# A change to a kernel

A Trainium2 kernel in raw Bass. Each change is traced through the code before it is run; then its result is given, and at the end why.

## The inputs

From the reference program:

~~~python
D_MODEL = 1024
BATCH = 1
SEQ = 1024
DEPTH = 1
DEC_BATCH = 8
DEC_SEQ = 1
PAST_LEN = 2048
PAGE_SIZE = 128
RW_HEADS = 8
RW_HEAD = 64
RW_WIDTH = RW_HEADS * RW_HEAD
DECAY_LORA = 64
AAA_LORA = 64
GATE_LORA = 128
RW_COLS = 3 * RW_WIDTH + DECAY_LORA + AAA_LORA + GATE_LORA
RW_GN_EPS = 1e-5 * RW_HEAD * RW_HEAD
DA_HEADS = 4
DA_QK = 64
DA_V = 2 * DA_QK
DA_QK_WIDTH = 2 * DA_HEADS * DA_QK
DA_V_WIDTH = DA_HEADS * DA_V
DA_COLS = 2 * DA_QK_WIDTH + DA_V_WIDTH
GATE_COLS = 2 * D_MODEL
IN_COLS = RW_COLS + DA_COLS + GATE_COLS
D_FF = 128 * ((8 * D_MODEL // 3 + 127) // 128)
ROPE_THETA = 10000.0
Q_BLOCK = 128
NORM_EPS = 1e-6
F32 = jnp.float32
kernel_name = "rwkv7_diffattn_macaron_hybrid_step"
~~~

The reference program's inputs, by name, type and shape:

~~~text
x_prompt: float32 [1, 1024, 1024]
x_sample: float32 [8, 1, 1024]
cache_k: float32 [1, 160, 128, 8, 64]
cache_v: float32 [1, 160, 128, 4, 128]
state_wkv: float32 [1, 8, 8, 64, 64]
state_shift: float32 [1, 8, 1792]
page_table: int32 [8, 16]
ffn1_norm: float32 [1, 1024]
ffn1_up: float32 [1, 1024, 5632]
ffn1_down: float32 [1, 2816, 1024]
mix_norm: float32 [1, 1024]
w_in: float32 [1, 1024, 5376]
gate_bias: float32 [1, 2048]
rw_mu: float32 [1, 1792]
rw_w0: float32 [1, 512]
rw_w2: float32 [1, 64, 512]
rw_a0: float32 [1, 512]
rw_a2: float32 [1, 64, 512]
rw_g2: float32 [1, 128, 512]
rw_k_k: float32 [1, 512]
rw_k_a: float32 [1, 512]
rw_r_k: float32 [1, 8, 64]
rw_ln_w: float32 [1, 512]
rw_ln_b: float32 [1, 512]
da_lq1: float32 [1, 64]
da_lk1: float32 [1, 64]
da_lq2: float32 [1, 64]
da_lk2: float32 [1, 64]
da_subln: float32 [1, 512]
w_proj_a: float32 [1, 512, 1024]
w_proj_b: float32 [1, 512, 1024]
w_out: float32 [1, 1024, 1024]
ffn2_norm: float32 [1, 1024]
ffn2_up: float32 [1, 1024, 5632]
ffn2_down: float32 [1, 2816, 1024]
final_norm: float32 [1024]
~~~

## The kernel

This version passes the check below. Parts that the changes do not touch are left out, as marked.

~~~python
import concourse.bass as bass
from concourse import mybir
from concourse.alu_op_type import AluOpType as ALU
from contextlib import ExitStack
import math
import numpy as np
F32 = mybir.dt.float32
F32R = mybir.dt.float32r
I32 = mybir.dt.int32
ACT = mybir.ActivationFunctionType
AX = mybir.AxisListType.X
ds = bass.ds
P = 128
D = 1024
KT = D // P
NP = 1024
NS = 8
NT = NP + NS
# ... lines 19 to 23 left out
RW_COLS = 3 * RW + 256
ZT = RW_COLS // P
HP = 4
QT0, VT0, GT0 = ZT, ZT + 2 * HP, ZT + 3 * HP
GT = 2 * KT
C = 64
NC = NP // C
PAGES = 16
PAGE = 128
N_PHYS = 160
# ... lines 34 to 36 left out
SCALE = 64 ** -0.5
# ... lines 38 to 57 left out
def shape_constants():
# ... lines 59 to 78 left out
    inv = (np.float32(10000.0) ** (-np.arange(32, dtype=np.float32) / np.float32(32))).astype(np.float32)
    ang = (pos[None, :] * inv[r % 32][:, None]).astype(np.float32)
    sign = np.where(r % 64 < 32, 1.0, -1.0).astype(np.float32)[:, None]
    rot = np.stack([np.cos(ang), np.sin(ang) * sign], 1).astype(np.float32)
    fresh = np.broadcast_to((np.arange(NP) % C != 0).astype(np.float32), (P, NP)).copy()
    return table, rot, fresh
# ... lines 85 to 104 stand in the diff
     ("ld_made", HP), ("ck_bt", NC), ("state_new", HP), ("y_var", HP)],
    [("ck_kt", NC),
     ("bonus_prod", HP), ("merged", KT)],
    [("ck_rt", NC)],
    [("pre_done", HP), ("y_final", HP)],
    [("ck_x", NC), ("ya_split", HP)],
    [("w_ready", 32), ("ck_aak", 2 * NC)],
    [("w_hi_moved", 16), ("ck_ar", 2 * NC)],
]
PRIMED = {
# ... lines 115 to 121 stand in the diff
        super().__init__()
        self.nc, self.ctx, self.base = nc, ctx, {}
        for line in LINES:
# ... lines 125 to 133 left out
    def make(self, name):
        return self.ctx.enter_context(self.nc.semaphore("s_" + name))
# ... lines 136 to 138 left out
    def at(self, name, n):
        return self[name], n + self.base.get(name, 0)
def build(nc, A):
    ctx = ExitStack()
    with ctx:
        ev = Events(nc, ctx)
        base = (nc.sbuf_base + 63) // 64 * 64
        TILE = NT * 4
        place = [base]
        def at(name, cols, offset=None, dt=F32):
            if offset is None:
                offset = place[0]
                place[0] = (place[0] + cols * 4 + 31) // 32 * 32
            return nc.alloc_sbuf_tensor_at(name, [P, cols], dt, offset=offset)
# ... lines 153 to 157 left out
        def tiles(name, first, n, dt=F32):
            return at(name, n * NT, arena + first * TILE, dt)[:, :].rearrange("p (k n) -> p k n", n=NT)
        def cols(name, first, n):
            return at(name, n, arena + first * TILE)[:, :]
        T = at("tmp", 2 * NT)[:, :].rearrange("p (s n) -> p s n", n=NT)
        rstd = at("rstd", NT)[:, :]
# ... lines 164 to 167 left out
        vsam = at("v_sample", HP * NS)[:, :].rearrange("p (h b) -> p h b", b=NS)
        small = at("small", 64)[:, :]
        idle = at("idle", 4)[:, :]
        wsam = at("decay_sample", HP * NS)[:, :].rearrange("p (h b) -> p h b", b=NS)
        ptab = nc.alloc_sbuf_tensor_at("pages", [1, NS * PAGES], I32, offset=place[0])
        place[0] += NS * PAGES * 4
        assert place[0] <= nc.sbuf_usable_end, (place[0], nc.sbuf_usable_end)
        def K(name, n=None):
            width = n or dict(CONST_COLS)[name]
            return const[:, CONST_AT[name]:CONST_AT[name] + width]
        def param(name, i=0, n=1):
            return par[:, ROW[name] + i:ROW[name] + i + n]
        X = tiles("x_res", 0, KT)
        H = [tiles("h_hi", 8, KT, F32R), tiles("h_lo", 16, KT, F32R)]
# ... lines 182 to 185 left out
        Q = tiles("q_rot", 0, HP)
        Kr = tiles("k_rot", 4, HP)
        Vt = tiles("v_feat", 24, HP)
        rot = tiles("rotary", 28, 2)
        Vtok = cols("v_tok", 30, 8 * 512).rearrange("p (t n) -> p t n", n=512)
# ... lines 191 to 203 stand in the diff
        Z = tiles("z_mix", 24, ZT)
        Rf, Kf, Vf = Z[:, 0:4], Z[:, 4:8], Z[:, 8:12]
        CUM = tiles("cum_y", 4, HP)
        KKn = tiles("kk", 16, HP)
# ... lines 208 to 214 left out
        def work(n, two=False):
# ... lines 216 to 228 left out
        Yd, T1d, Ud, Sd = [h4(work(512)) for _ in range(4)]
        bd_last = used[0]
        btok, ktok = h4(work(512)), h4(work(512))
        vts, Ys = h4(T[:, 1, 0:256]), h4(T[:, 1, 256:512])
# ... lines 233 to 239 stand in the diff
        wfin = cols("wkv_out", 14, HP * 64).rearrange("p (h n) -> p h n", h=HP)
        zrow = cols("z_rows", 14, P)
        G2 = cols("lora_g2b", 15, 512)
        YA = [tiles("ya_hi", 16, HP, F32R), tiles("ya_lo", 20, HP, F32R)]
# ... lines 244 to 249 left out
        PS = ctx.enter_context(nc.psum_tensor("ps", [P, 8, 512], F32))
        PSf = PS[:, :, :].rearrange("p a n -> p (a n)")
# ... lines 252 to 259 left out
        w_in = A["w_in"][0]
        wsrc = {n: A[n][0].rearrange("(k p) n -> p k n", p=P)
                for n in ("ffn1_up", "ffn1_down", "ffn2_up", "ffn2_down", "w_in", "w_proj_a", "w_proj_b", "w_out")}
        ck = A["cache_k"].rearrange("l n t m d -> (l n) t (m d)")
        cv = A["cache_v"].rearrange("l n t h d -> (l n) t (h d)")
        GROUPS = [(0, 8), (8, 8), (16, 6)]
        PAIRS_FFN = FT + len(GROUPS) * KT // 2
        AT_QK = PAIRS_FFN
        AT_V = AT_QK + HP
        AT_GATES = AT_V + HP // 2
        AT_Z = AT_GATES + GT // 2
        AT_MERGE = AT_Z + ZT // 2
        AT_OUT = AT_MERGE + KT // 2
        AT_FFN2 = AT_OUT + KT // 2
        def loop(eng, n, body, end=False):
# ... lines 275 to 281 left out
        def bc(a, n):
            return a.broadcast_to([a.shape[0], a.shape[1], n])
        def over_heads(a):
            return a.unsqueeze(1).broadcast_to([a.shape[0], HP, a.shape[1]])
        halves = (slice(0, 64), slice(64, 128))
        def settle(eng):
            if eng is nc.scalar:
                nc.scalar.activation(idle[:, 0:1], idle[:, 1:2], ACT.Copy)
# ... lines 290 to 295 stand in the diff
        @block.sync
        def _(sp):
            def load_unit(s, c, src, nk=KT, second=None):
                sp.wait_ge(*ev.at(f"w_split{s}", c))
                h = HP
                sp.dma_start(stg[s][:, 0:h, :], src[:, 0:h]).then_inc(ev[f"w_loaded{s}"], 16)
                sp.dma_start(stg[s][:, h:nk, :], src[:, h:nk] if second is None else second)\
                    .then_inc(ev[f"w_loaded{s}"], 16)
            sp.dma_start(const, A["const_table"]).then_inc(ev["params_loaded"], 16)
# ... lines 305 to 330 left out
            def w_loads(first, name, tile, n):
                with sp.Fori(0, n // 2) as i:
                    for s in range(2):
# ... lines 334 to 371 stand in the diff
                              second=wsrc["w_proj_b"][:, :, ds((i * 2 + s) * P, P)])
            w_loads(AT_OUT, "w_out", 0, KT)
            ffn_loads(AT_FFN2, "ffn2_up", "ffn2_down")
        @block.gpsimd
        def _(pool):
            pool.wait_ge(*ev.at("h_ready", 2 * KT))
            pool.dma_start(x_save.rearrange("k p n -> p k n"), X).then_inc(ev["x_saved"], 16)
            pool.dma_start(rot, A["const_rotary"]).then_inc(ev["rotary_loaded"], 16)
            with pool.Fori(0, GT // 2) as i:
                for s in range(2):
                    pool.wait_ge(*ev.at(f"psum_free{s}", i + (AT_GATES + 1)))
# ... lines 383 to 400 left out
            pool.dma_start(A["shift_sample"][0].rearrange("b (m p) -> (b m) p", p=P), zrow[ZT:9 * ZT, :])\
                .then_inc(ev["z_stored"], 16)
            pool.wait_ge(*ev.at("ck_zeroed", 1))
            with pool.Fori(0, NC) as c:
# ... lines 405 to 410 left out
                for q in halves:
                    nc.gpsimd.tensor_copy(vtd[q, :, q], Vf[q, :, ds(c * C, C)]).then_inc(ev["ck_diag"], 1)
                    pool.drain()
            pool.wait_ge(*ev.at("wkv_made", 2))
# ... lines 415 to 425 stand in the diff
            with pool.Fori(0, KT // 2) as i:
                for s in range(2):
                    pool.wait_ge(*ev.at(f"psum_free{s}", i + AT_MERGE))
# ... lines 429 to 434 left out
            pool.dma_start(X, x_save.rearrange("k p n -> p k n")).then_inc(ev["x_back"], 16)
            for t in range(9):
                pool.wait_ge(*ev.at(f"y_moved{t % 2}", t // 2 + 1))
# ... lines 438 to 444 stand in the diff
            ev.prime(act, "scalar")
            sc = nc.scalar
            def split(s, c):
                act.wait_ge(*ev.at(f"w_loaded{s}", (c + 1) * 32))
                act.wait_ge(*ev.at(f"unit_done{s}", c))
                sc.activation(whi[s], stg[s], ACT.Copy).then_inc(ev[f"w_high{s}"], 1)
            for k in range(1, KT, 2):
                act.wait_ge(*ev.at("x_trans", k + 1))
                sc.activation(X[:, k, :], PSf[:, 1536:1536 + NT], ACT.Copy).then_inc(ev["x_moved1"], 1)
# ... lines 454 to 495 left out
            def values(i, end):
                for s in range(2):
# ... lines 498 to 500 left out
                    sc.activation(flat(Vt[:, ds(i * 2 + s, 1), :]).rearrange("p (c n) -> p c n", c=NCH), dense[s],
                                  ACT.Copy).then_inc(ev[f"psum_free{s}"], 1)
            loop(act, HP // 2, values)
            def gates(i, end):
                for s in range(2):
                    if s == 0 or not end:
                        split(1 - s, i + (AT_GATES + s))
                    act.wait_ge(*ev.at(f"unit_done{s}", i + (AT_GATES + 1)))
                    act.wait_ge(*ev.at(f"gate_saved{s}", 16 * i))
# ... lines 510 to 519 stand in the diff
                if t >= 2:
                    act.wait_ge(*ev.at(f"k_stored{t % 2}", 16 * (t // 2)))
                sc.activation(kout[t % 2][0:n, :], PS[0:n, 2 + t % 2, :], ACT.Copy).then_inc(ev["k_tok_made"], 1)
# ... lines 523 to 528 stand in the diff
                act.wait_ge(*ev.at("neg_max", step + 1))
                if step >= 2:
                    act.wait_ge(*ev.at("o_done", step - 1))
                for m in range(2):
                    sc.activation(pr[:, s, m, 0:n], PSf[:, m * 1024:m * 1024 + n], ACT.Exp,
                                  bias=small[:, 16 + 4 * s + m:17 + 4 * s + m], scale=SCALE,
                                  accum_out=small[:, 18 + 4 * s + m:19 + 4 * s + m]).then_inc(ev["probs_made"], 1)
                act.wait_ge(*ev.at("w_trans_lo", step + 1))
# ... lines 537 to 551 stand in the diff
                    act.wait_ge(*ev.at("o_mean", h - 1))
                sc.activation(T[:, h % 2, :], Q[:, h, :], ACT.Square).then_inc(ev["o_sq"], 1)
                act.wait_ge(*ev.at("o_mean", h + 1))
                sc.activation(rstd, rstd, ACT.Sqrt).then_inc(ev["o_root"], 1)
# ... lines 556 to 580 left out
            with act.Fori(0, NC) as c:
# ... lines 582 to 603 left out
                sc.activation(Ud[q, :, q], ps4(5)[q], ACT.Copy).then_inc(ev["ck_u_act"], 1)
                act.wait_ge(*ev.at("ck_y", c + 1))
                settle(nc.scalar)
                sc.activation(CUM[:, :, ds(c * C, C)], ps4(6), ACT.Copy).then_inc(ev["ck_y_out"], 1)
            for h in range(HP):
                act.wait_ge(*ev.at("y_centred", h + 1))
                sc.activation(T[:, 1, :], T[:, 0, :], ACT.Square).then_inc(ev["y_sq"], 1)
                act.wait_ge(*ev.at("y_var", h + 1))
                sc.activation(rstd, rstd, ACT.Sqrt).then_inc(ev["y_root"], 1)
# ... lines 613 to 619 stand in the diff
            split(0, AT_MERGE)
            def merge(i, end):
                for s in range(2):
                    split(1 - s, i + (AT_MERGE + s))
                    act.wait_ge(*ev.at("merge_full", i * 2 + (s + 1)))
                    settle(nc.scalar)
                    sc.activation(flat(M[0][:, ds(i * 2 + s, 1), :]), T[:, 0, :], ACT.Copy).then_inc(ev["merge_high"], 1)
# ... lines 627 to 640 left out
        def _(dve):
            ev.prime(dve, "vector")
            v = nc.vector
            def in_turn(instruction):
                dve.drain()
# ... lines 646 to 650 left out
            in_turn(v.tensor_copy(par, PS[:, 7, 0:NROWS]).then_inc(ev["par_moved"], 1))
            in_turn(v.tensor_copy(zshift, PS[:, 7, P:P + NS * ZT].rearrange("p (b m) -> p b m", m=ZT)).then_inc(ev["par_moved"], 1))
# ... lines 653 to 658 left out
                in_turn(v.tensor_copy(X[:, k, :], PSf[:, 0:NT]).then_inc(ev["x_moved0"], 1))
# ... lines 660 to 716 left out
            def qk(dst, pair):
                def rope(i, end):
                    for s in range(2):
                        split(1 - s, i + (AT_QK + pair + s))
                        dve.wait_ge(*ev.at(f"unit_done{s}", i + (AT_QK + pair + 1)))
# ... lines 722 to 726 left out
                        dve.wait_ge(*ev.at(f"psum_free{s}", i + (AT_QK + pair + 1)))
                        in_turn(v.tensor_tensor(o, o, T[:, s, :], ALU.add).then_inc(ev["rope_done"], 1))
                loop(dve, HP // 2, rope, False)
            qk(Q, 0)
            qk(Kr, HP // 2)
            def values(i, end):
# ... lines 733 to 743 stand in the diff
                n = P if t < 8 else NS
# ... lines 745 to 794 stand in the diff
            def pages(a):
                return a.rearrange("p (b m) -> p b m", b=NS).unsqueeze(2).broadcast_to([P, NS, PAGES, 2 * HP])
            in_turn(v.tensor_tensor(VIEW_SC, VIEW_SC, pages(smax), ALU.subtract).then_inc(ev["s_shifted"], 1))
            in_turn(v.tensor_tensor(sself, sself, smax, ALU.subtract).then_inc(ev["s_shifted"], 1))
            dve.wait_ge(*ev.at("s_exp", 2))
            in_turn(v.tensor_reduce(smx, SC.rearrange("p (b g m) -> p b m g", b=NS, g=PAGES), AX, ALU.add)\
                .then_inc(ev["s_sum_part"], 1))
            dve.wait_ge(*ev.at("s_sum", 1))
# ... lines 803 to 807 left out
            in_turn(v.tensor_tensor(sexp, sexp, ssum, ALU.mult))
            two = SC.rearrange("p (n a) -> p a n", a=2)
            in_turn(v.tensor_tensor(Wp, two[:, 0], two[:, 1], ALU.subtract).then_inc(ev["s_weights"], 1))
# ... lines 811 to 824 stand in the diff
                dve.wait_ge(*ev.at("o_root", h + 1))
                in_turn(v.reciprocal(rstd, rstd))
                in_turn(v.scalar_tensor_tensor(Q[:, h, :], Q[:, h, :], param("da_subln", h), rstd, ALU.mult, ALU.mult)\
# ... lines 828 to 837 left out
                    in_turn(v.tensor_copy(zlast[:, :, ds(m, 1)], z[:, NP - 1:NT].unsqueeze(2)).then_inc(ev["z_last"], 1))
# ... lines 839 to 846 left out
            in_turn(v.tensor_copy(zrow[0:9 * ZT, :], PS[0:9 * ZT, 7, 0:P]).then_inc(ev["z_rows_made"], 1))
# ... lines 848 to 874 left out
            with dve.Fori(0, NC) as c:
# ... lines 876 to 919 left out
                in_turn(v.tensor_tensor(Ss, Ss, ps4(7), ALU.add))
                in_turn(v.tensor_tensor(Ss, Ss, bc(Pb[:, :, 64:65], 64), ALU.mult))
                in_turn(v.tensor_copy(Sd[0:64, :, 0:64], Ss[0:64]))
                in_turn(v.tensor_copy(Sd[64:128, :, 64:128], Ss[64:128]).then_inc(ev["ck_state"], 1))
# ... lines 924 to 930 stand in the diff
                                    vec.unsqueeze(2).broadcast_to([P, NS, 64]), ALU.mult).then_inc(ev["row_diag"], 1))
                dve.wait_ge(*ev.at("rows_made", h + 1))
                row = [PS[:, n, :].rearrange("p (b j) -> p b j", b=NS) for n in range(5)]
# ... lines 934 to 1007 left out
        def _(pe):
            ev.prime(pe, "tensor")
            mm = nc.tensor.matmul
# ... lines 1011 to 1017 left out
            def unit(s, c, R, nk=KT):
                pe.wait_ge(*ev.at(f"w_split{s}", c + 1))
                pe.wait_ge(*ev.at(f"psum_free{s}", c))
                product(s, R, nk, 0, s).then_inc(ev[f"unit_done{s}"], 1)
# ... lines 1022 to 1026 left out
            nc.tensor.transpose(PS[:, 7, 0:NROWS], prow[0:NROWS, :], K("ident")[0:NROWS, 0:NROWS])
            nc.tensor.transpose(PS[:, 7, P:P + NS * ZT], srow[0:NS * ZT, :], K("ident")[0:NS * ZT, 0:NS * ZT])\
                .then_inc(ev["par_trans"], 1)
            pe.wait_ge(*ev.at("x_loaded", 16 * 9))
            for k in range(KT):
                base = 1536 * (k % 2)
# ... lines 1033 to 1035 left out
                    nc.tensor.transpose(PSf[:, base + t * P:base + (t + 1) * P], xin[:, t, k * P:(k + 1) * P], K("ident"))
                nc.tensor.transpose(PSf[:, base + NP:base + NT], xin[0:NS, 8, k * P:(k + 1) * P], K("ident")[0:NS, 0:NS])\
# ... lines 1038 to 1062 left out
            pe.wait_ge(*ev.at("h_ready", 2 * KT))
            def units(first, n, R):
                def body(i, end):
# ... lines 1066 to 1072 stand in the diff
            pe.wait_ge(*ev.at("psum_free0", AT_Z))
            pe.wait_ge(*ev.at("psum_free1", AT_Z))
            pe.wait_ge(*ev.at("rope_done", 2 * HP))
            for t in range(9):
                n = P if t < 8 else NS
                if t >= 2:
                    pe.wait_ge(*ev.at("v_tok_made", t - 1))
                    pe.wait_ge(*ev.at("k_tok_made", t - 1))
                for h in range(HP):
                    last = nc.tensor.transpose(PS[0:n, t % 2, h * P:(h + 1) * P], Vt[:, h, t * P:t * P + n], K("ident"))
                last.then_inc(ev["v_trans"], 1)
# ... lines 1084 to 1092 stand in the diff
                pe.wait_ge(*ev.at("probs_made", 2 * step))
                for m in range(2):
                    q = halves[m]
# ... lines 1096 to 1099 left out
                last.then_inc(ev["scores_done"], 1)
            scores(0)
            for step in range(8 * HP):
                qi, h, s = step // HP, step % HP, step % 2
                if step + 1 < 8 * HP:
                    scores(step + 1)
                pe.wait_ge(*ev.at("w_ready", step + 1))
                pe.wait_ge(*ev.at("w_lo_moved", step))
                for t in range(qi + 1):
                    if t == 4 and step > 4 * HP:
                        pe.wait_ge(*ev.at("w_hi_moved", step - 4 * HP))
# ... lines 1111 to 1114 left out
                    elif t == qi:
                        last.then_inc(ev["w_trans_hi"], 1)
# ... lines 1117 to 1153 stand in the diff
                if h:
                    pe.wait_ge(*ev.at("o_mean", h))
                column_sums(0, K("ones"), T[:, h % 2, :]).then_inc(ev["o_sq_sum"], 1)
            pe.wait_ge(*ev.at("o_mean", HP))
            units(AT_Z, ZT, H)
            pe.wait_ge(*ev.at("z_last", ZT))
            nc.tensor.transpose(PS[0:9 * ZT, 7, 0:P], flat(zlast), K("ident")).then_inc(ev["z_rows_trans"], 1)
            pe.wait_ge(*ev.at("psum_free0", AT_MERGE))
            pe.wait_ge(*ev.at("psum_free1", AT_MERGE))
# ... lines 1163 to 1191 left out
                    nc.tensor.transpose(ps4(5, 0, 128)[:, h], vtd[:, h], K("ident"))
                    nc.tensor.transpose(ps4(3, 0, 128)[:, h], btd[:, h], K("ident"))
                    last = nc.tensor.transpose(ps4(4, 0, 128)[:, h], ktd[:, h], K("ident"))
# ... lines 1195 to 1235 left out
                last = nc.tensor.transpose(ps4(0, 0, 128)[:, h], Sd[:, h], K("ident"))
# ... lines 1237 to 1275 left out
            for t in range(9):
# ... lines 1277 to 1279 left out
                base = 1024 * (t % 2)
                for k in range(KT):
                    last = nc.tensor.transpose(PSf[0:n, base + k * P:base + (k + 1) * P], X[:, k, t * P:t * P + n], K("ident"))
# ... lines 1283 to 1293 left out
def kernel(**inputs):
# ... lines 1295 to 1299 left out
    arrays, A = {}, {}
    for name in _INS:
        a = _np.ascontiguousarray(inputs[name])
        arrays["in_" + name] = a
        A[name] = nc.dram_tensor("in_" + name, a.shape, _mybir.dt.from_np(a.dtype), kind="ExternalInput").ap()
    for name, a in zip(("const_table", "const_rotary", "const_fresh"), shape_constants()):
        arrays[name] = _np.ascontiguousarray(a)
        A[name] = nc.dram_tensor(name, a.shape, F32, kind="ExternalInput").ap()
    for name, shape in _OUTS:
        A[name] = nc.dram_tensor("out_" + name, shape, F32, kind="ExternalOutput").ap()
# ... lines 1310 to 1312 left out
~~~

## The check

Each version is built for the chip and then run in the instruction-level simulator with its race detector on. The run must end, and the outputs must be finite and agree with the reference within bounds. A version can fail by a data race, a semaphore race, a deadlock, NaN or inf, wrong values, a read of memory that it has not written, or a refusal by the build. The simulator fills memory that was never written with NaN and refuses most reads of bytes that still belong to an earlier tile.

## Change 1, to the kernel above

~~~diff
--- before.py
+++ after.py
@@ -85,20 +85,19 @@
 LINES = [
     [("x_saved", 16), ("gate_saved0", 8 * GT)],
     [("rotary_loaded", 16), ("gate_saved1", 8 * GT)],
-    [("x_moved1", 4), ("lam_exp", 1), ("k_tok_made", 9), ("probs_made", 64), ("q_bc", NS), ("s_exp", 2), ("o_sq", HP),
+    [("x_moved1", 4), ("q_bc", NS), ("lam_exp", 1), ("k_tok_made", 9), ("s_exp", 2), ("probs_made", 64), ("o_sq", HP),
      ("z_act", 2), ("lora_act", 2 * HP), ("ck_p", 2 * NC), ("y_sq", HP), ("yb_high", HP), ("merge_high", KT), ("y_moved1", 4)],
     [("w_lo_moved", 32), ("o_root", HP), ("kk_sq", HP), ("ck_tok_moved", 4 * NC), ("y_root", HP)],
     [("o_moved", 32), ("w_sample", HP), ("ck_r_moved", NC), ("ya_high", HP)],
     [("kk_norm", HP), ("ck_t1_act", LEVELS * NC)],
-    [("par_trans", 1), ("x_trans", KT), ("lam_sums", 1), ("v_trans", 9), ("scores_done", 32), ("s_self", 1),
-     ("q_rows", NS), ("s_sum", 1), ("o_sq_sum", HP), ("z_rows_trans", 1), ("lora_made", HP), ("ck_gram", NC),
+    [("par_trans", 1), ("x_trans", KT), ("s_self", 1), ("q_rows", NS), ("lam_sums", 1), ("v_trans", 9), ("s_sum", 1),
+     ("scores_done", 32), ("o_sq_sum", HP), ("z_rows_trans", 1), ("lora_made", HP), ("ck_gram", NC),
      ("wkv_trans", 1), ("rows_made", HP), ("y_sum", HP), ("y_trans", 9)],
     [("k_trans", 9), ("w_trans_lo", 32), ("kk_sum", HP), ("ck_tok", NC), ("y_sq_sum", HP)],
     [("w_trans_hi", 16), ("ck_r", NC), ("bonus_sum", HP)],
     [("o_done", 32), ("ck_t1", LEVELS * NC), ("g_made", HP)],
-    [("par_moved", 2), ("x_moved0", 4), ("v_tok_made", 9), ("neg_max", 32), ("s_self_prod", 1),
-     ("s_self_moved", 2), ("q_diag", NS), ("s_max_part", 1), ("s_shifted", 2), ("s_sum_part", 1),
-     ("s_weights", 2), ("o_sample", NS), ("o_mean", HP), ("z_last", ZT), ("z_rows_made", 1),
+    [("par_moved", 2), ("x_moved0", 4), ("s_self_prod", 1), ("s_self_moved", 2), ("q_diag", NS), ("s_max_part", 1),
+     ("v_tok_made", 9), ("s_shifted", 2), ("s_sum_part", 1), ("s_weights", 2), ("neg_max", 32), ("o_mean", HP), ("z_last", ZT), ("z_rows_made", 1),
      ("kk_scaled", HP), ("ck_zeroed", 1), ("ck_at", NC), ("wkv_made", 2), ("row_diag", 5 * HP),
      ("y_centred", HP), ("yb_split", HP), ("merge_full", KT), ("y_moved0", 5)],
     [("lam_prod", 1), ("yb_done", HP),
@@ -115,7 +114,7 @@
     "scalar": ["ck_y_out"],
     "vector": ["w_split0", "w_split1", "psum_free0", "psum_free1", "ff_full", "z_mixed0", "z_mixed1",
                "k_used0", "k_used1", "k_used2", "k_used3", "ck_state"],
-    "tensor": ["unit_done0", "unit_done1", "v_used0", "v_used1", "v_used2", "v_used3"],
+    "tensor": ["unit_done0", "unit_done1"],
 }
 class Events(dict):
     def __init__(self, nc, ctx):
@@ -191,13 +190,15 @@
         pr = tiles("probs", 34, 4)[:, :, 0:NP].rearrange("p (s m) n -> p s m n", m=2)
         wT = [cols(f"w_trans{s}", 38 + s, NP) for s in range(2)]
         kout = [cols(f"k_out{s}", 34 + s, 512) for s in range(2)]
-        ring = cols("kv_ring", 30, 16 * 512).rearrange("p (g j n) -> p g j n", g=4, j=4)
-        prod = cols("kq_prod", 24, 4 * 512)
-        SC = cols("score_sums", 26, 1024)
-        Wp = cols("s_weights", 27, 512)
-        Qbc = tiles("q_bcast", 27, 1)[:, 0, 512:1024]
-        Qdg = cols("q_diag", 28, 512)
-        sm = cols("s_small", 29, 512)
+        kring = cols("key_ring", 30, 16 * 512).rearrange("p (g j n) -> p g j n", g=4, j=4)
+        vring = cols("value_ring", 24, 8 * 512).rearrange("p (g j n) -> p g j n", g=2, j=4)
+        prod = cols("kq_prod", 38, 4 * 512)
+        SC = cols("score_sums", 28, 1024)
+        Qbc = cols("q_bcast", 29, 512)
+        Wp = cols("s_weights", 29, 512)
+        Qdg = tiles("q_diag", 29, 1)[:, 0, 512:1024]
+        sm = rstd[:, 0:512]
+        osum = rstd[:, 512:1024]
         smax, sself, ssum, sexp = sm[:, 0:64], sm[:, 64:128], sm[:, 128:192], sm[:, 192:256]
         wself, qk_cols = sm[:, 256:288], sm[:, 320:352]
         smaxp, vw = sm[:, 352:416], sm[:, 416:420]
@@ -233,7 +234,7 @@
         vtok = h4(work(512, True))
         LTs, arbs, arks, Xs, T1s = [h4(work(256, True)) for _ in range(5)]
         Rs, Us, Ss = h4(T[:, 0, 0:256]), h4(T[:, 0, 256:512]), h4(T[:, 0, 512:768])
-        St = cols("state", 8, HP * 512).rearrange("p (h b j) -> p h b j", h=HP, b=NS)
+        St = at("state", 2 * KT * P, base)[:, :].rearrange("p (h b j) -> p h b j", h=HP, b=NS)
         dg = cols("row_diag", 10, 5 * 512).rearrange("p (v b j) -> p v b j", v=5, b=NS)
         stm = cols("state_tmp", 13, 512).rearrange("p (b j) -> p b j", b=NS)
         sa = small[:, 8:16]
@@ -290,6 +291,8 @@
             else:
                 nc.gpsimd.tensor_tensor(idle[:, 2:3], idle[:, 1:2], idle[:, 1:2], ALU.add)
             eng.drain()
+        STEPS = 8 * HP
+        FILL_STEP = [s for s in range(HP, STEPS) for _ in range(2 if s >= STEPS - HP else 1)]
         VIEW_SC = SC.rearrange("p (b g m) -> p b g m", b=NS, g=PAGES)
         VIEW_W = Wp.rearrange("p (b g h) -> p b g h", b=NS, g=PAGES)
         block = ctx.enter_context(nc.Block())
@@ -334,38 +337,37 @@
                         load_unit(s, i + first, wsrc[name][:, :, ds((i * 2 + (tile + s)) * P, P)])
             ffn_loads(0, "ffn1_up", "ffn1_down")
             w_loads(AT_QK, "w_in", QT0, 3 * HP)
-            w_loads(AT_GATES, "w_in", GT0, GT)
+            def cache_page(slot, cache, at, done):
+                page = sp.value_load(ptab[0:1, at], min_val=0, max_val=N_PHYS - 1)
+                sp.dma_start(slot, cache[ds(page, 1)].rearrange("a t n -> (a t) n")).then_inc(ev[done], 16)
             sp.wait_ge(*ev.at("pages_loaded", 16))
-            sp.wait_ge(*ev.at("o_done", 8 * HP))
-            sp.wait_ge(*ev.at("v_stored", 16 * 9))
-            sp.wait_ge(*ev.at("k_stored0", 16 * 5))
-            sp.wait_ge(*ev.at("k_stored1", 16 * 4))
-            for what, cache in enumerate((ck, cv)):
-                with sp.Fori(0, NS) as b:
-                    for g in range(4):
-                        if what == 0:
-                            sp.wait_ge(*ev.at(f"k_used{g}", b))
-                        else:
-                            sp.wait_ge(*ev.at(f"k_used{g}", NS))
-                            sp.wait_ge(*ev.at(f"v_used{g}", b))
+            with sp.Fori(0, GT // 2) as i:
+                for s in range(2):
+                    load_unit(s, i + AT_GATES, wsrc["w_in"][:, :, ds((i * 2 + (GT0 + s)) * P, P)])
+                    for g in (2 * s, 2 * s + 1):
+                        sp.wait_ge(*ev.at(f"k_used{g}", i))
                         for j in range(4):
-                            page = sp.value_load(ptab[0:1, ds(b * PAGES + (4 * g + j), 1)],
-                                                 min_val=0, max_val=N_PHYS - 1)
-                            sp.dma_start(ring[:, g, j, :], cache[ds(page, 1)].rearrange("a t n -> (a t) n"))\
-                                .then_inc(ev[f"page_loaded{g}"], 16)
+                            cache_page(kring[:, g, j, :], ck, ds(i * PAGES + (4 * g + j), 1), f"key_pages{g}")
+            sp.wait_ge(*ev.at("v_trans", 9))
+            sp.wait_ge(*ev.at("s_self_prod", 1))
+            for f in range(4 * NS):
+                if f >= 2:
+                    sp.wait_ge(*ev.at("value_used", f - 1))
+                for j in range(4):
+                    cache_page(vring[:, f % 2, j, :], cv, slice(4 * f + j, 4 * f + j + 1), f"value_pages{f % 2}")
             w_loads(AT_Z, "w_in", 0, ZT)
             sp.wait_ge(*ev.at("unit_done1", AT_MERGE))
-            sp.wait_ge(*ev.at("v_used3", NS))
             sp.dma_start(lw2[0:64, :], A["rw_w2"][0]).then_inc(ev["lora_loaded"], 16)
             sp.dma_start(lw2[64:128, :], A["rw_a2"][0]).then_inc(ev["lora_loaded"], 16)
             sp.dma_start(fresh, A["const_fresh"]).then_inc(ev["lora_loaded"], 16)
+            sp.wait_ge(*ev.at("w_split0", AT_MERGE))
+            sp.wait_ge(*ev.at("w_split1", AT_MERGE))
+            for b in range(NS):
+                sp.dma_start(St[:, :, b, :], A["state_wkv"][0, b].rearrange("(h two) i j -> (two i) h j", two=2))\
+                    .then_inc(ev["state_loaded"], 16)
             sp.wait_ge(*ev.at("wkv_trans", 1))
-            for h in range(HP):
-                for b in range(NS):
-                    sp.dma_start(St[:, h, b, :],
-                                 A["state_wkv"][0, b].rearrange("h i j -> (h i) j")[h * P:(h + 1) * P, :])\
-                        .then_inc(ev["state_loaded"], 16)
             sp.dma_start(G2, A["rw_g2"][0]).then_inc(ev["g2_loaded"], 16)
+            sp.wait_ge(*ev.at("state_stored", 16 * NS))
             with sp.Fori(0, KT // 2) as i:
                 for s in range(2):
                     load_unit(s, i + AT_MERGE, wsrc["w_proj_a"][:, :, ds((i * 2 + s) * P, P)],
@@ -415,11 +417,10 @@
             for two in range(2):
                 pool.dma_start(A["wkv_prompt"][0, 0].rearrange("(h two) i j -> two i h j", two=2)[two],
                                wfin[halves[two]]).then_inc(ev["wkv_stored"], 16)
-            for h in range(HP):
-                pool.wait_ge(*ev.at("state_new", h + 1))
-                for b in range(NS):
-                    pool.dma_start(A["wkv_sample"][0, b].rearrange("h i j -> (h i) j")[h * P:(h + 1) * P, :],
-                                   St[:, h, b, :]).then_inc(ev["state_stored"], 16)
+            pool.wait_ge(*ev.at("state_new", HP))
+            for b in range(NS):
+                pool.dma_start(A["wkv_sample"][0, b].rearrange("(h two) i j -> (two i) h j", two=2), St[:, :, b, :])\
+                    .then_inc(ev["state_stored"], 16)
             pool.wait_ge(*ev.at("ya_split", HP))
             pool.wait_ge(*ev.at("gate_saved0", 16 * (GT // 2)))
             pool.wait_ge(*ev.at("gate_saved1", 16 * (GT // 2)))
@@ -438,7 +439,7 @@
                 dst = A["y_prompt"][0, t * P:(t + 1) * P, :] if t < 8 else A["y_sample"][:, 0, :]
                 pool.dma_start(dst, yout[t % 2][0:P if t < 8 else NS, :]).then_inc(ev[f"y_stored{t % 2}"], 16)
             for name, n in (("y_stored0", 5), ("y_stored1", 4), ("v_stored", 9), ("k_stored0", 5), ("k_stored1", 4),
-                            ("z_stored", 2), ("wkv_stored", 2), ("state_stored", HP * NS)):
+                            ("z_stored", 2), ("wkv_stored", 2), ("state_stored", NS)):
                 pool.wait_ge(*ev.at(name, 16 * n))
         @block.scalar
         def _(act):
@@ -510,10 +511,15 @@
                     settle(nc.scalar)
                     sc.activation(ch3(T[:, s, :]), dense[s], ACT.Sigmoid,
                                   bias=par[:, ds(i * 2 + (ROW["gate_bias"] + s), 1)]).then_inc(ev[f"psum_free{s}"], 1)
+                    if s == 0:
+                        act.wait_ge(*ev.at("q_rows", i + 1))
+                        act.wait_ge(*ev.at("k_used3", i))
+                        sc.activation(Qbc, PS[:, 6, :], ACT.Copy).then_inc(ev["q_bc"], 1)
             act.wait_ge(*ev.at("rope_done", 2 * HP))
             loop(act, GT // 2, gates, True)
             act.wait_ge(*ev.at("lam_sums", 1))
             sc.activation(small[:, 0:2], PS[:, 7, 0:2], ACT.Exp).then_inc(ev["lam_exp"], 1)
+            act.wait_ge(*ev.at("k_used3", NS))
             for t in range(9):
                 n = P if t < 8 else NS
                 act.wait_ge(*ev.at("k_trans", t + 1))
@@ -523,6 +529,9 @@
             act.wait_ge(*ev.at("k_stored0", 16 * 5))
             act.wait_ge(*ev.at("k_stored1", 16 * 4))
             act.wait_ge(*ev.at("v_stored", 16 * 9))
+            act.wait_ge(*ev.at("s_shifted", 2))
+            sc.activation(SC, SC, ACT.Exp, scale=SCALE).then_inc(ev["s_exp"], 1)
+            sc.activation(sexp, sself, ACT.Exp, scale=SCALE).then_inc(ev["s_exp"], 1)
             for step in range(8 * HP):
                 qi, s = step // HP, step % 2
                 n = (qi + 1) * P
@@ -537,15 +546,12 @@
                 lo = min(4, qi + 1) * P
                 sc.activation(wT[s][:, 0:lo], PS[:, 4, 0:lo], ACT.Copy).then_inc(ev["w_lo_moved"], 1)
                 act.wait_ge(*ev.at("o_done", step + 1))
-                sc.activation(Q[:, step % HP, qi * P:(qi + 1) * P], PS[:, 6 + s, 0:P], ACT.Copy)\
+                sc.activation(Q[:, step % HP, qi * P:(qi + 1) * P], PS[:, 6, 0:P], ACT.Copy)\
                     .then_inc(ev["o_moved"], 1)
-            with act.Fori(0, NS) as b:
-                act.wait_ge(*ev.at("q_rows", b + 1))
-                act.wait_ge(*ev.at("k_used3", b))
-                sc.activation(Qbc, PS[:, 6, :], ACT.Copy).then_inc(ev["q_bc"], 1)
-            act.wait_ge(*ev.at("s_shifted", 2))
-            sc.activation(SC, SC, ACT.Exp, scale=SCALE).then_inc(ev["s_exp"], 1)
-            sc.activation(sexp, sself, ACT.Exp, scale=SCALE).then_inc(ev["s_exp"], 1)
+                for b in range(NS):
+                    if FILL_STEP[4 * b + 3] == step:
+                        act.wait_ge(*ev.at("value_used", 4 * b + 4))
+                        sc.activation(osum[0:HP, :], PS[0:HP, 7, :], ACT.Copy).then_inc(ev["osum_moved"], 1)
             for h in range(HP):
                 act.wait_ge(*ev.at("o_sample", NS))
                 if h >= 2:
@@ -613,7 +619,6 @@
                 act.wait_ge(*ev.at("y_final", h + 1))
                 sc.activation(YA[0][:, h, :], T[:, 0, :], ACT.Copy).then_inc(ev["ya_high"], 1)
             act.wait_ge(*ev.at("ya_split", HP))
-            act.wait_ge(*ev.at("state_stored", 16 * HP * NS))
             act.wait_ge(*ev.at("wkv_stored", 32))
             for h in range(HP):
                 sc.activation(YB[0][:, h, :], Q[:, h, :], ACT.Copy).then_inc(ev["yb_high"], 1)
@@ -733,11 +738,34 @@
                 split(1, i + AT_V)
                 split(0, i + (AT_V + 1))
             loop(dve, HP // 2, values, False)
+            dve.wait_ge(*ev.at("rope_done", 2 * HP))
+            dve.wait_ge(*ev.at("psum_free0", AT_GATES))
+            dve.wait_ge(*ev.at("psum_free1", AT_GATES))
+            in_turn(v.tensor_copy(vsam, Vt[:, :, NP:NT]))
+            qk3 = qk_cols.rearrange("p (h b) -> p h b", b=NS)
+            in_turn(v.tensor_tensor(qk3, Q[:, :, NP:NT], Kr[:, :, NP:NT], ALU.mult).then_inc(ev["s_self_prod"], 1))
+            dve.wait_ge(*ev.at("s_self", 1))
+            for a in range(2):
+                in_turn(v.tensor_copy(sself.rearrange("p (b h a) -> p a h b", h=HP, a=2)[:, a],
+                              PS[:, 7, 32 * a:32 * a + 32].rearrange("p (h b) -> p h b", b=NS)).then_inc(ev["s_self_moved"], 1))
             def gates(i, end):
+                in_turn(v.tensor_tensor(Qdg.rearrange("p (h n) -> p h n", h=HP), over_heads(K("ident")),
+                                bc(Q[:, :, ds(i + NP, 1)], P), ALU.mult).then_inc(ev["q_diag"], 1))
                 split(1, i + AT_GATES)
                 if not end:
                     split(0, i + (AT_GATES + 1))
+                dve.wait_ge(*ev.at("q_bc", i + 1))
+                for g in range(4):
+                    dve.wait_ge(*ev.at(f"key_pages{g}", i * 64 + 64))
+                    in_turn(v.tensor_tensor(prod.rearrange("p (j n) -> p j n", j=4), kring[:, g],
+                                    Qbc.unsqueeze(1).broadcast_to([P, 4, 512]), ALU.mult).then_inc(ev[f"k_used{g}"], 1))
+                    dve.wait_ge(*ev.at(f"k_used{g}", i + 1))
+                    in_turn(v.tensor_reduce(SC[:, ds(i * 128 + 32 * g, 32)], prod.rearrange("p (a d) -> p a d", d=64), AX,
+                                    ALU.add))
             loop(dve, GT // 2, gates, True)
+            smx = smaxp.rearrange("p (b m) -> p b m", b=NS)
+            in_turn(v.tensor_reduce(smx, SC.rearrange("p (b g m) -> p b m g", b=NS, g=PAGES), AX, ALU.max)\
+                .then_inc(ev["s_max_part"], 1))
             dve.wait_ge(*ev.at("lam_exp", 1))
             in_turn(v.scalar_tensor_tensor(small[:, 3:4], small[:, 0:1], LAM_INIT, small[:, 1:2], ALU.add, ALU.subtract))
             for t in range(9):
@@ -745,50 +773,6 @@
                 dve.wait_ge(*ev.at("v_trans", t + 1))
                 dst = Vtok[:, t, :] if t < 8 else wT[1][:, 0:512]
                 in_turn(v.tensor_copy(dst[0:n, :], PS[0:n, t % 2, :]).then_inc(ev["v_tok_made"], 1))
-            for step in range(8 * HP):
-                qi, s = step // HP, step % 2
-                n = (qi + 1) * P
-                scores = PSf[:, 0:2048].rearrange("p (m n) -> p m n", m=2)
-                dve.wait_ge(*ev.at("scores_done", step + 1))
-                diag = scores[:, :, qi * P:n]
-                in_turn(v.tensor_tensor(diag, diag, K("causal").unsqueeze(1).broadcast_to([P, 2, P]), ALU.add))
-                top = small[:, 24 + 2 * s:26 + 2 * s]
-                in_turn(v.tensor_reduce(top, scores[:, :, 0:n], AX, ALU.max))
-                in_turn(v.tensor_scalar(small[:, 16 + 4 * s:18 + 4 * s], top, -SCALE, None, ALU.mult).then_inc(ev["neg_max"], 1))
-                dve.wait_ge(*ev.at("probs_made", 2 * step + 2))
-                inv = small[:, 28 + 2 * s:30 + 2 * s]
-                in_turn(v.reciprocal(inv, small[:, 18 + 4 * s:20 + 4 * s]))
-                in_turn(v.tensor_tensor(inv[:, 1:2], inv[:, 1:2], small[:, 3:4], ALU.mult))
-                p2 = pr[:, s, 1, 0:n]
-                in_turn(v.tensor_scalar(p2, p2, inv[:, 1:2], None, ALU.mult))
-                p1 = pr[:, s, 0, 0:n]
-                in_turn(v.scalar_tensor_tensor(p1, p1, inv[:, 0:1], p2, ALU.mult, ALU.subtract).then_inc(ev["w_ready"], 1))
-                if qi >= 4:
-                    dve.wait_ge(*ev.at("w_trans_hi", step + 1 - 4 * HP))
-                    in_turn(v.tensor_copy(wT[s][:, 512:n], PS[:, 5, 0:n - 512]).then_inc(ev["w_hi_moved"], 1))
-            dve.wait_ge(*ev.at("o_moved", 8 * HP))
-            dve.wait_ge(*ev.at("v_tok_made", 9))
-            in_turn(v.tensor_copy(vsam, Vt[:, :, NP:NT]))
-            qk3 = qk_cols.rearrange("p (h b) -> p h b", b=NS)
-            in_turn(v.tensor_tensor(qk3, Q[:, :, NP:NT], Kr[:, :, NP:NT], ALU.mult).then_inc(ev["s_self_prod"], 1))
-            dve.wait_ge(*ev.at("s_self", 1))
-            for a in range(2):
-                in_turn(v.tensor_copy(sself.rearrange("p (b h a) -> p a h b", h=HP, a=2)[:, a],
-                              PS[:, 7, 32 * a:32 * a + 32].rearrange("p (h b) -> p h b", b=NS)).then_inc(ev["s_self_moved"], 1))
-            with dve.Fori(0, NS) as b:
-                in_turn(v.tensor_tensor(Qdg.rearrange("p (h n) -> p h n", h=HP), over_heads(K("ident")),
-                                bc(Q[:, :, ds(b + NP, 1)], P), ALU.mult).then_inc(ev["q_diag"], 1))
-                dve.wait_ge(*ev.at("q_bc", b + 1))
-                for g in range(4):
-                    dve.wait_ge(*ev.at(f"page_loaded{g}", b * 64 + 64))
-                    in_turn(v.tensor_tensor(prod.rearrange("p (j n) -> p j n", j=4), ring[:, g],
-                                    Qbc.unsqueeze(1).broadcast_to([P, 4, 512]), ALU.mult).then_inc(ev[f"k_used{g}"], 1))
-                    dve.wait_ge(*ev.at(f"k_used{g}", b + 1))
-                    in_turn(v.tensor_reduce(SC[:, ds(b * 128 + 32 * g, 32)], prod.rearrange("p (a d) -> p a d", d=64), AX,
-                                    ALU.add))
-            smx = smaxp.rearrange("p (b m) -> p b m", b=NS)
-            in_turn(v.tensor_reduce(smx, SC.rearrange("p (b g m) -> p b m g", b=NS, g=PAGES), AX, ALU.max)\
-                .then_inc(ev["s_max_part"], 1))
             dve.wait_ge(*ev.at("s_max_all", 1))
             dve.wait_ge(*ev.at("s_self_moved", 2))
             in_turn(v.tensor_tensor(smax, smax, sself, ALU.max))
@@ -811,14 +795,37 @@
             two = sexp.rearrange("p (n a) -> p a n", a=2)
             in_turn(v.tensor_tensor(wself, two[:, 0], two[:, 1], ALU.subtract).then_inc(ev["s_weights"], 1))
             dve.wait_ge(*ev.at("s_weights", 2))
-            with dve.Fori(0, NS // 2) as i:
-                for q in range(2):
-                    b = i * 2 + q
-                    in_turn(v.tensor_tensor(vw.unsqueeze(2), vsam[:, :, ds(b, 1)],
-                                    wself.rearrange("p (b h) -> p h b", b=NS)[:, :, ds(b, 1)], ALU.mult))
-                    dve.wait_ge(*ev.at("v_used3", b + 1))
-                    in_turn(v.tensor_tensor(Q[:, :, ds(b + NP, 1)], PS[:, 4 * q:4 * q + 4, 0:1], vw.unsqueeze(2), ALU.add)\
-                        .then_inc(ev["o_sample"], 1))
+            def sample_out(b):
+                in_turn(v.tensor_tensor(vw.unsqueeze(2), vsam[:, :, b:b + 1],
+                                wself.rearrange("p (b h) -> p h b", b=NS)[:, :, b:b + 1], ALU.mult))
+                dve.wait_ge(*ev.at("osum_trans", b + 1))
+                in_turn(v.tensor_tensor(Q[:, :, NP + b:NP + b + 1], PS[:, 7, 0:HP].unsqueeze(2), vw.unsqueeze(2), ALU.add)\
+                    .then_inc(ev["o_sample"], 1))
+            for step in range(8 * HP):
+                qi, s = step // HP, step % 2
+                n = (qi + 1) * P
+                scores = PSf[:, 0:2048].rearrange("p (m n) -> p m n", m=2)
+                dve.wait_ge(*ev.at("scores_done", step + 1))
+                diag = scores[:, :, qi * P:n]
+                in_turn(v.tensor_tensor(diag, diag, K("causal").unsqueeze(1).broadcast_to([P, 2, P]), ALU.add))
+                top = small[:, 24 + 2 * s:26 + 2 * s]
+                in_turn(v.tensor_reduce(top, scores[:, :, 0:n], AX, ALU.max))
+                in_turn(v.tensor_scalar(small[:, 16 + 4 * s:18 + 4 * s], top, -SCALE, None, ALU.mult).then_inc(ev["neg_max"], 1))
+                dve.wait_ge(*ev.at("probs_made", 2 * step + 2))
+                inv = small[:, 28 + 2 * s:30 + 2 * s]
+                in_turn(v.reciprocal(inv, small[:, 18 + 4 * s:20 + 4 * s]))
+                in_turn(v.tensor_tensor(inv[:, 1:2], inv[:, 1:2], small[:, 3:4], ALU.mult))
+                p2 = pr[:, s, 1, 0:n]
+                in_turn(v.tensor_scalar(p2, p2, inv[:, 1:2], None, ALU.mult))
+                p1 = pr[:, s, 0, 0:n]
+                in_turn(v.scalar_tensor_tensor(p1, p1, inv[:, 0:1], p2, ALU.mult, ALU.subtract).then_inc(ev["w_ready"], 1))
+                if qi >= 4:
+                    dve.wait_ge(*ev.at("w_trans_hi", step + 1 - 4 * HP))
+                    in_turn(v.tensor_copy(wT[s][:, 512:n], PS[:, 5, 0:n - 512]).then_inc(ev["w_hi_moved"], 1))
+                for b in range(NS):
+                    if FILL_STEP[4 * b + 3] == step - 1:
+                        sample_out(b)
+            sample_out(NS - 1)
             for h in range(HP):
                 dve.wait_ge(*ev.at("o_sq_sum", h + 1))
                 in_turn(v.tensor_scalar(ch3(rstd), dense[0], 1.0 / P, EPS, ALU.mult, ALU.add).then_inc(ev["o_mean"], 1))
@@ -924,7 +931,7 @@
             dve.wait_ge(*ev.at("wkv_trans", 1))
             for q in halves:
                 in_turn(v.tensor_copy(wfin[q], ps4(0, 0, 128)[q, :, q]).then_inc(ev["wkv_made"], 1))
-            dve.wait_ge(*ev.at("state_loaded", 16 * HP * NS))
+            dve.wait_ge(*ev.at("state_loaded", 16 * NS))
             for h in range(HP):
                 for n, vec in enumerate((KKn[:, h, NP:NT], wsam[:, h, :], Bf[:, h, NP:NT], Kf[:, h, NP:NT], Rf[:, h, NP:NT])):
                     in_turn(v.tensor_tensor(dg[:, n], K("ident_stack").unsqueeze(1).broadcast_to([P, NS, 64]),
@@ -1066,7 +1073,20 @@
                     for s in range(2):
                         unit(s, i + first, R)
                 loop(pe, n // 2, body)
-            units(AT_QK, 3 * HP + GT, H)
+            units(AT_QK, 3 * HP, H)
+            pe.wait_ge(*ev.at("s_self_prod", 1))
+            mm(PS[:, 7, 0:32], K("top_ones"), qk_cols, start=True, stop=True)
+            mm(PS[:, 7, 32:64], K("bottom_ones"), qk_cols, start=True, stop=True).then_inc(ev["s_self"], 1)
+            def gates(i, end):
+                unit(0, i + AT_GATES, H)
+                pe.wait_ge(*ev.at("q_diag", i + 1))
+                pe.wait_ge(*ev.at("q_bc", i))
+                mm(PS[:, 6, :], K("ones"), Qdg, start=True, stop=True).then_inc(ev["q_rows"], 1)
+                unit(1, i + AT_GATES, H)
+            gates(0, False)
+            with pe.Fori(1, GT // 2) as i:
+                gates(i, False)
+            pe.wait_ge(*ev.at("s_self_moved", 2))
             pe.wait_ge(*ev.at("lam_prod", 1))
             mm(PS[:, 7, 0:1], K("top_ones"), small[:, 2:3], start=True, stop=True)
             mm(PS[:, 7, 1:2], K("bottom_ones"), small[:, 2:3], start=True, stop=True).then_inc(ev["lam_sums"], 1)
@@ -1084,9 +1104,27 @@
                 for h in range(HP):
                     last = nc.tensor.transpose(PS[0:n, 2 + t % 2, h * P:(h + 1) * P], Kr[:, h, t * P:t * P + n], K("ident"))
                 last.then_inc(ev["k_trans"], 1)
+            pe.wait_ge(*ev.at("s_sum_part", 1))
+            pe.wait_ge(*ev.at("lam_exp", 1))
+            mm(PS[:, 7, 0:64], K("ones"), smaxp, start=True, stop=True).then_inc(ev["s_sum"], 1)
             pe.wait_ge(*ev.at("v_tok_made", 9))
             pe.wait_ge(*ev.at("k_tok_made", 9))
-            pe.wait_ge(*ev.at("lam_exp", 1))
+            def weight_values(f):
+                b = f // 4
+                pe.wait_ge(*ev.at(f"value_pages{f % 2}", 64 * (f // 2 + 1)))
+                if f % 4 == 0:
+                    pe.wait_ge(*ev.at("s_weights", 2))
+                    if b:
+                        pe.wait_ge(*ev.at("o_sample", b))
+                for j in range(4):
+                    g = 4 * (f % 4) + j
+                    last = mm(PS[0:HP, 7, :], VIEW_W[:, b, g, :], vring[:, f % 2, j, :], start=(g == 0), stop=(g == PAGES - 1))
+                last.then_inc(ev["value_used"], 1)
+            def turn_sums(b):
+                pe.wait_ge(*ev.at("osum_moved", b + 1))
+                for h in range(HP):
+                    last = mm(PS[:, 7, h:h + 1], osum[0:HP, h * P:(h + 1) * P], K("ident")[0:HP, h:h + 1], start=True, stop=True)
+                last.then_inc(ev["osum_trans"], 1)
             def scores(step):
                 qi, h = step // HP, step % HP
                 n = (qi + 1) * P
@@ -1117,37 +1155,19 @@
                 pe.wait_ge(*ev.at("w_lo_moved", step + 1))
                 if qi >= 4:
                     pe.wait_ge(*ev.at("w_hi_moved", step + 1 - 4 * HP))
-                if step >= 2:
-                    pe.wait_ge(*ev.at("o_moved", step - 1))
+                if step:
+                    pe.wait_ge(*ev.at("o_moved", step))
                 for t in range(qi + 1):
-                    last = mm(PS[:, 6 + s, 0:P], Vtok[:, t, h * P:(h + 1) * P], wT[s][:, t * P:(t + 1) * P],
+                    last = mm(PS[:, 6, 0:P], Vtok[:, t, h * P:(h + 1) * P], wT[s][:, t * P:(t + 1) * P],
                               start=(t == 0), stop=(t == qi))
                 last.then_inc(ev["o_done"], 1)
-            pe.wait_ge(*ev.at("o_moved", 8 * HP))
-            pe.wait_ge(*ev.at("s_self_prod", 1))
-            mm(PS[:, 7, 0:32], K("top_ones"), qk_cols, start=True, stop=True)
-            mm(PS[:, 7, 32:64], K("bottom_ones"), qk_cols, start=True, stop=True).then_inc(ev["s_self"], 1)
-            with pe.Fori(0, NS) as b:
-                pe.wait_ge(*ev.at("q_diag", b + 1))
-                pe.wait_ge(*ev.at("q_bc", b))
-                mm(PS[:, 6, :], K("ones"), Qdg, start=True, stop=True).then_inc(ev["q_rows"], 1)
-            pe.wait_ge(*ev.at("s_self_moved", 2))
-            pe.wait_ge(*ev.at("s_sum_part", 1))
-            mm(PS[:, 7, 0:64], K("ones"), smaxp, start=True, stop=True).then_inc(ev["s_sum"], 1)
-            pe.wait_ge(*ev.at("s_weights", 2))
-            pe.wait_ge(*ev.at("q_bc", NS))
-            with pe.Fori(0, NS // 2) as i:
-                for q in range(2):
-                    b = i * 2 + q
-                    pe.wait_ge(*ev.at("o_sample", i * 2))
-                    for g in range(4):
-                        pe.wait_ge(*ev.at(f"page_loaded{g}", b * 64 + (64 * NS + 64)))
-                        for j in range(4):
-                            for h in range(HP):
-                                last = mm(PS[:, 4 * q + h, 0:1], ring[:, g, j, h * P:(h + 1) * P],
-                                          VIEW_W[:, ds(b, 1), 4 * g + j, h],
-                                          start=(g == 0 and j == 0), stop=(g == 3 and j == 3))
-                        last.then_inc(ev[f"v_used{g}"], 1)
+                for b in range(NS):
+                    if FILL_STEP[4 * b + 3] == step - 1:
+                        turn_sums(b)
+                for f in range(4 * NS):
+                    if FILL_STEP[f] == step:
+                        weight_values(f)
+            turn_sums(NS - 1)
             pe.wait_ge(*ev.at("o_sample", NS))
             for h in range(HP):
                 pe.wait_ge(*ev.at("o_sq", h + 1))
~~~

### Trace

1. Hunks in order.
 - `LINES`: `q_bc`, `s_exp`, `s_self`, `q_rows`, `s_sum`, `s_self_prod` and others move within their shared lines; `o_sample` leaves its line.
 - `PRIMED`: `v_used*` removed.
 - Buffers: `kring` at slot 30, `vring` 24, `prod` 38, `SC` 28, `Qbc`/`Wp`/`Qdg` 29; `sm` and `osum` inside `rstd`. `St` goes to `base`.
 - `STEPS` and `FILL_STEP` added.
 - SP: key pages beside the gate weights, value pages in two slots, state loads per `b`.
 - Pool: state stores per `b`, with the final count `NS`.
 - ACT: `Qbc` copy inside `gates`, earlier `s_exp`, output in bank 6 only, `osum` copy.
 - DVE: sample scores inside `gates`, softmax before attention, `sample_out`.
 - PE: `s_self`, `q_rows` in `gates`, `weight_values`, `turn_sums`, single bank 6.

2. Space. A slot is 1032*4 = 4128 B. `kring` is 32768 B against 8*4128 = 33024, so slots 30-37. `vring` is 16384 B, slots 24-27. `prod` is 8192 against 8256, slots 38-39. `SC` is 4096 in slot 28. `Qbc` and `Wp` take the first 2048 B of slot 29, `Qdg` the next 2048. `sm` is rstd 0:512, `osum` 512:1024 of 1032. No new tensor spills over its neighbour.

3. Do the shared semaphores still count in program order? ACT: x_moved1, q_bc (8 trips, GT//2 = 8 = NS), lam_exp, k_tok_made, s_exp, probs_made. PE: s_self, q_rows, lam_sums, v_trans, s_sum, scores_done. DVE: s_self_prod, s_self_moved, q_diag, s_max_part, v_tok_made, s_shifted, s_sum_part, s_weights, neg_max. Each matches its `LINES` row. `o_sample` interleaves with `neg_max` and is no longer in that row, so it cannot disturb it. The new names `key_pages*`, `value_pages*`, `value_used`, `osum_*` are outside the printed lines; `Events` creation is left out.

4. Can the gates loop deadlock? Trip i: DVE issues `q_diag`, then `split(1,i)`, `split(0,i+1)`, then waits `q_bc` i+1. SP `load_unit(1,i)` follows waits on `k_used0/1` >= i, and `load_unit(0,i+1)` follows `k_used2/3` >= i; all came from DVE trip i-1. ACT reaches `split(0,i+1)` only after its `q_bc`, which needs `q_rows` i+1. PE gives that after `unit(0,i)`, whose weights were split in DVE trip i-1, and after `q_diag` i+1, which DVE already issued. PE's `q_bc` i is the previous trip. For i=0 that wait is just the base 4 from `x_moved1`. The last trip skips the `split(0)` on both ACT and DVE. No cycle.

5. Key data. `key_pages{g}` gains 4*16 = 64 per trip and the wait is `i * 64 + 64`; the next loads wait `k_used{g}`. Only the full total is waited for, so the Trainium skill's DMA page warning about partial counts of overlapping transfers is met. `Qbc` is rewritten after `k_used3` >= i, and `Qdg` after `q_bc`, which follows PE's read.

6. Who last used those slots? Rotary (28-29) is read by DVE rope before `q_diag`. Key loads start after `load_unit(0,AT_GATES)` waits `w_split0`, well past the first FFN. `kout` at 34-35 overlaps `kring`; ACT waits `k_used3` NS. `Vtok` is written by DVE after its own key reads. `pr` follows `k_stored`, and `wT` follows `v_stored`. `SP` waits `pages_loaded` earlier than before; the line loading `ptab` is left out, so whether that load precedes the gates is not shown.

7. `vring` replaces `Vt`. SP waits `v_trans` 9 and `s_self_prod` 1; the copy to `vsam` precedes the latter on DVE, drained by `in_turn`. `vsam` itself reads after `psum_free0/1` >= AT_GATES, which ACT's V copies raise.

8. `rstd` reuse. First write of `sm` is `qk_cols`, after rope. The next norm write, `o_mean`, comes after `sample_out(NS - 1)`, which waits `osum_trans` 8; PE has then read `osum` and DVE has read `wself`. Closed.

9. Softmax before attention: DVE v_tok_made 9, then `s_max_all` from Pool (lines left out). ACT waits `k_stored`/`v_stored`, then `s_shifted`, then gives `s_exp`; PE waits `s_sum_part` after its k transposes, on which ACT's `k_tok_made` depends. Pool's stores depend only on those tokens. The former order also needed the stores before the sample maximum, so Pool's printed neighbours suggest no cycle.

10. `FILL_STEP`: steps 4..27 once (24) and 28..31 twice (8), 32 in all = 4*NS. Ends of samples: f=3 at step 7, f=7 at 11, f=27 at 29, f=31 at 31.
 Trip b=0: PE step 7 issues its output, then `weight_values(3)`, `value_used` 4. ACT, after `o_moved` 8, copies `osum`. PE step 8 issues its output, `turn_sums(0)`, then `weight_values(4)`, which waits `o_sample` 1; DVE gives that at the end of step 8, after `w_ready` 9, which PE has already passed.
 Middle and late, b=6: ACT copies at step 29; PE and DVE at step 30; `weight_values(28)` waits `o_sample` 7.
 Last, b=7: ACT copies at step 31, PE and DVE after their loops. No cycle.

11. Value ring. Fill f+2 waits `value_used` f+1, so slot f%2 is free. `value_pages` waits 64, 128, and so on, with no later fill in flight on the slot. Page index 4f+j = 16b+4g+j agrees with the table.

12. Bank 7 accumulation. A sample's 16 matmuls have `start` at g=0 only and span four fills. Do other groups in bank 7 clear the bits midway? `turn_sums(b-1)` runs before `weight_values(4b)`, and scores use 0-3, transposes 4-5, output 6. ACT reads bank 7 after `value_used`; PE turns after `osum_moved`; DVE reads after `osum_trans`; the next sample waits `o_sample`. `s_sum` was read before `s_weights`. No collision and no lost sum.

13. Values. Row h of the product holds head h's weights against all 512 columns. `osum[0:HP, h*P:...]` against `ident[0:HP, h:h+1]` selects row h and column block h, a [128,1] result. `VIEW_W` has order (b,g,h), as `SC` has (b, page, h, a) with 128 per sample. Shapes fit: lhsT [128,4] and rhs [128,512]; then [4,128] and [4,1]. Both outputs lie within one bank.

14. Bank 6 single: PE waits `o_moved` >= step, so every earlier output has been copied; before step 0 the last `Qbc` copy precedes the `k_tok_made` that PE waited for.

15. State. `St` is 2*8*128 = 2048 columns = HP*512. SP waits both `w_split` at AT_MERGE before loading, and merge loads wait `state_stored` 16*NS; this suits an alias of the staging at `base`, whose line is left out. `(two i) h j` merges, as two has stride 64*64, and partition two*64+i equals the old layout. Eight loads and eight stores match both counts. The removed ACT wait guarded `St` at slots 8-9, which it no longer occupies. The removed `v_used3` wait is covered by `unit_done1` AT_MERGE, later on PE.

16. Unrolled `value_load` grows to 128 calls on SP plus 16 in a loop. Whether registers are reused is not shown and the Trainium skill does not say; this is a residual build risk, with the unseen `ptab` load.

17. Nothing printed fails. The riskiest new access is the shared bank 7 across PE, ACT and DVE, closed by `pe.wait_ge(*ev.at("o_sample", b))` with `osum_moved` and `osum_trans`. The forecast is a pass.

Verdict before the run: it passes the check (chance of passing: 78 in 100).

### Result

The version passed the check.

## Why change 1 passed

A near version deadlocked:

~~~text
DeadlockException: Deadlock detected!
simulate(): machine quiescent with 6 timeline(s) still parked — deadlock:
  Core 0: DVE waits for PE, PE waits for DVE.
  The program has branches, so an instruction said to be still to come may never run.
  Core 0: DVE is stuck at I-4845 (TensorCopy, kernel.py:749): s_par_trans (Sem106) is 10 and must be >= 11. PE I-8095 (Matmult, kernel.py:1084) would add 1, but comes 1 instruction after I-8094, where PE is stuck; 72 more instructions would add to it.
[cut]
~~~

From that version to this one:

~~~diff
--- before.py
+++ after.py
@@ -91,5 +91,5 @@
     [("o_moved", 32), ("w_sample", HP), ("ck_r_moved", NC), ("ya_high", HP)],
     [("kk_norm", HP), ("ck_t1_act", LEVELS * NC)],
-    [("par_trans", 1), ("x_trans", KT), ("lam_sums", 1), ("s_self", 1), ("q_rows", NS), ("v_trans", 9), ("s_sum", 1),
+    [("par_trans", 1), ("x_trans", KT), ("s_self", 1), ("q_rows", NS), ("lam_sums", 1), ("v_trans", 9), ("s_sum", 1),
      ("scores_done", 32), ("o_sq_sum", HP), ("z_rows_trans", 1), ("lora_made", HP), ("ck_gram", NC),
      ("wkv_trans", 1), ("rows_made", HP), ("y_sum", HP), ("y_trans", 9)],
~~~

The easiest place to break was the shared counter. `Events.at` returns `n + self.base.get(name, 0)`, so a name's threshold depends on its position in `LINES`. The change moves `s_self` and `q_rows` ahead of `lam_sums` on PE, and the row must follow: `("par_trans", 1), ("x_trans", KT), ("s_self", 1), ("q_rows", NS), ("lam_sums", 1)`. Then `s_self` has base 1 + 8 = 9, and DVE's `dve.wait_ge(*ev.at("s_self", 1))` asks for 10, the value PE reaches with its `s_self` matmul.

The near version listed `lam_sums` before `s_self`. The base became 10 and the wait 11, while PE still issued `s_self` first. The message agrees: `s_par_trans` "is 10 and must be >= 11", at a DVE TensorCopy, which is the `sself` copy. The next adder, PE I-8095, is likely the first `q_rows` matmul. PE is stuck one instruction earlier, likely on `q_diag`, which DVE issues only after those copies. Each waits for the other.

The deciding rule comes from the code: names sharing a semaphore must be incremented in row order. The message confirms the count.

The trace in hindsight. The forecast was right. Step 3 decided it: it set PE's order "s_self, q_rows, lam_sums, v_trans, s_sum, scores_done" against the `LINES` row, the point on which the near version failed, though without working out the threshold of 10. Step 17 put the main risk in bank 7; the run that failed did so on the counter order instead. Steps 6, 9, 15 and 16 rested partly on left-out lines: the `ptab` load, Pool's `s_max_all`, the staging address and register use by `value_load`. The pass settles those doubts for the build and the simulator; nothing was run on a chip.

To carry over. When a change moves an increment earlier among names that share one counting semaphore, recompute each name's base from the table and compare it with the engine's new issue order, before the first wait on it.
